# A change to a kernel

A Trainium2 kernel in Tile. Each change is traced through the code before it is run; then its result is given, and at the end why.

## The inputs

From the reference program:

~~~python
D_MODEL = 2048
BATCH = 1
SEQ = 256
DEPTH = 1
DEC_BATCH = 8
DEC_SEQ = 8
PAST_LEN = 2048
PAGE_SIZE = 128
MIX_WIDTH = D_MODEL
S5_WIDTH = MIX_WIDTH // 2
S5_GROUP = 16
S5_GROUPS = S5_WIDTH // S5_GROUP
S5_STATE = 64
RET_WIDTH = MIX_WIDTH - S5_WIDTH
RET_HEADS = 8
RET_HEAD_DIM = RET_WIDTH // RET_HEADS
RET_CHUNK = 128
ROPE_BASE = 10000.0
D_FF = ((8 * D_MODEL + 2) // 3 + 255) // 256 * 256
IN_WIDTH = S5_WIDTH + 4 * RET_WIDTH
NORM_EPS = 1e-6
kernel_name = "hybrid_s5_retention_decode_step"
_drawn_inputs = setup_inputs
def setup_inputs(seed: int = 0) -> dict:
    key = jax.random.key(seed)
    ks = jax.random.split(key, 24)
    nrm = jax.random.normal
    n_idx = jnp.arange(S5_STATE, dtype=jnp.float32)
    return {
        "x_prompt": nrm(ks[0], (BATCH, SEQ, D_MODEL), jnp.float32),
        "x_sample": nrm(ks[1], (DEC_BATCH, DEC_SEQ, D_MODEL), jnp.float32),
        "state_s5_re": 0.5 * nrm(ks[2], (DEPTH, DEC_BATCH, S5_GROUPS, S5_STATE), jnp.float32),
        "state_s5_im": 0.5 * nrm(ks[3], (DEPTH, DEC_BATCH, S5_GROUPS, S5_STATE), jnp.float32),
        "state_ret": 0.5 * nrm(ks[4], (DEPTH, DEC_BATCH, RET_HEADS, RET_HEAD_DIM, RET_HEAD_DIM), jnp.float32),
        "norm_mix": 1.0 + 0.02 * nrm(ks[5], (DEPTH, D_MODEL), jnp.float32),
        "w_in": nrm(ks[6], (DEPTH, D_MODEL, IN_WIDTH), jnp.float32) * D_MODEL ** -0.5,
        "s5_lambda_re": -0.5 + 0.01 * nrm(ks[7], (DEPTH, S5_GROUPS, S5_STATE), jnp.float32),
        "s5_lambda_im": math.pi * n_idx + 0.01 * nrm(ks[8], (DEPTH, S5_GROUPS, S5_STATE), jnp.float32),
        "s5_log_step": jax.random.uniform(ks[9], (DEPTH, S5_GROUPS), jnp.float32,
                                          minval=math.log(1e-3), maxval=math.log(1e-1)),
        "s5_b_re": nrm(ks[10], (DEPTH, S5_GROUPS, S5_STATE, S5_GROUP), jnp.float32) * (2 * S5_GROUP) ** -0.5,
        "s5_b_im": nrm(ks[11], (DEPTH, S5_GROUPS, S5_STATE, S5_GROUP), jnp.float32) * (2 * S5_GROUP) ** -0.5,
        "s5_c_re": 0.5 * nrm(ks[12], (DEPTH, S5_GROUPS, S5_GROUP, S5_STATE), jnp.float32),
        "s5_c_im": 0.5 * nrm(ks[13], (DEPTH, S5_GROUPS, S5_GROUP, S5_STATE), jnp.float32),
        "s5_d": nrm(ks[14], (DEPTH, S5_WIDTH), jnp.float32),
        "s5_w_glu": nrm(ks[15], (DEPTH, S5_WIDTH, S5_WIDTH), jnp.float32) * S5_WIDTH ** -0.5,
        "s5_b_glu": 0.02 * nrm(ks[16], (DEPTH, S5_WIDTH), jnp.float32),
        "ret_gn_w": 1.0 + 0.02 * nrm(ks[17], (DEPTH, RET_WIDTH), jnp.float32),
        "w_out": nrm(ks[18], (DEPTH, MIX_WIDTH, D_MODEL), jnp.float32) * MIX_WIDTH ** -0.5,
        "norm_ffn": 1.0 + 0.02 * nrm(ks[19], (DEPTH, D_MODEL), jnp.float32),
        "w_ffn_in": nrm(ks[20], (DEPTH, D_MODEL, 2 * D_FF), jnp.float32) * D_MODEL ** -0.5,
        "w_ffn_out": nrm(ks[21], (DEPTH, D_FF, D_MODEL), jnp.float32) * D_FF ** -0.5,
        "norm_final": 1.0 + 0.02 * nrm(ks[22], (D_MODEL,), jnp.float32),
    }
def setup_inputs(seed=0):
    import zlib
    import numpy as np
    out = dict(_drawn_inputs(seed))
    spreads = {}
    factors = {'s5_lambda_re': 18.931,
     's5_b_glu': 28.218,
     'ret_gn_w': 6.929,
     'norm_ffn': 4.316,
     'norm_final': 7.994}
    for name, (base, spread) in spreads.items():
        noise = np.random.default_rng([zlib.crc32(name.encode()), seed]).standard_normal(out[name].shape)
        drawn = base * np.exp(spread * noise) if base else spread * noise
        out[name] = __import__('jax').numpy.asarray(drawn.astype(out[name].dtype))
    for name, factor in factors.items():
        out[name] = (out[name] * factor).astype(out[name].dtype)
    return out
~~~

## The kernel

This version passes the check below. Parts that the changes do not touch are left out, as marked.

~~~python
import heapq
from contextlib import ExitStack
from math import factorial
import numpy as np
import concourse.bass as bass
import concourse.tile as tile
from concourse import mybir
from concourse._compat import with_exitstack
from concourse.masks import make_identity
F32 = mybir.dt.float32
F32R = mybir.dt.float32r
I32 = mybir.dt.int32
AF = mybir.ActivationFunctionType
ALU = mybir.AluOpType
ADD, SUB, MUL = ALU.add, ALU.subtract, ALU.mult
PSUM = bass.MemoryType.PSUM
P = 128
D = 2048
KT = D // P
NP, NB, NS = 256, 8, 8
N = NP + NB * NS
H = 8
DF = 5632
FT = DF // P
FCH = 4
FCT = FT // FCH
EPS = 1e-6
LPAST = 2048
CH = 4
NCP = NP // CH
NC = N // CH
TAIL = ((0, 1), (1, 2), (2, 3), (3, 5), (5, 8), (8, 11))
NPAIR = 32
MAGIC = 12582912.0
WP2 = (4, 3, 3)
PI_PARTS = (3.140625, 9.67502593994140625e-4, 1.509957990978376432e-7)
LN2_PARTS = (0.693359375, -2.12194440e-4)
@with_exitstack
def hybrid_kernel(ctx, tc, xT, w_in, w_out, w_glu, w_fi, w_fo, vecs, s5p, bc, x0,
                  r0, trig, masks, kdec, bmask, gq,
                  yT, s5p_o, s5s_o, rp_o, rs_o):
    nc = tc.nc
    pe, act, dve, pool, sp = nc.tensor, nc.scalar, nc.vector, nc.gpsimd, nc.sync
    cst = ctx.enter_context(tc.tile_pool(name="cst", bufs=1))
    wp = ctx.enter_context(tc.tile_pool(name="wp", bufs=1))
    ps_acc = ctx.enter_context(tc.tile_pool(name="ps_acc", bufs=2, space=PSUM))
    def f(t):
        return t.bitcast(F32)
    ident = cst.tile([P, P], F32, name="ident")
    make_identity(nc, ident)
    ones = cst.tile([P, P], F32, name="ones")
    pool.memset(ones, 1.0)
    vec = cst.tile([P, vecs.shape[1]], F32, name="vec")
    bmk = cst.tile([P, 4], F32, name="bmk")
    kv = cst.tile([P, H, P], F32, name="kv")
# ... lines 56 to 60 left out
    def v(nm, i):
        return vec[:, voff[nm] + i:voff[nm] + i + 1]
# ... lines 63 to 68 left out
    def spawn(gen, delay=0.0):
        clk.n += 1
        heapq.heappush(clk.heap, (clk.now + delay, clk.n, gen))
    def run_due(flush=False):
        while clk.heap and (flush or clk.heap[0][0] <= clk.now):
            t, _, gen = heapq.heappop(clk.heap)
            clk.now = max(clk.now, t)
            try:
                d = next(gen)
            except StopIteration:
                continue
            spawn(gen, d)
    def mm(cost, *a, **k):
        pe.matmul(*a, **k)
        clk.now += cost
    def tr(out, in_):
        m = in_.shape[0]
        pe.transpose(out, in_, ident[:m, :m])
        clk.now += 0.12
    onesr = ones.bitcast(F32R)
    def keep_warm(n):
        pt = ps_acc.tile([P, 512], F32, name="warm_ps", tag="acc", bufs=2)
        for _ in range(n):
            pe.matmul(pt, onesr, onesr.unsqueeze(1).to_broadcast([P, 4, P]), start=True, stop=True)
    wpool = [wp, (3, 3, 3)]
    def wload(src, nk, offset=3000):
        out = []
        with tc.high_priority(offset=offset):
            for k0 in range(0, nk, 8):
                m = min(8, nk - k0)
                raw, hi, lo = (wpool[0].tile([P, 8, P], d, name=n, tag=n, bufs=wpool[1][i])
                               for i, (n, d) in enumerate((("raw", F32), ("hi", F32R), ("lo", F32R))))
                sp.dma_start(raw[:, :m], src[:, k0:k0 + m])
                act.copy(hi[:, :m], raw[:, :m])
                dve.tensor_tensor(lo[:, :m], raw[:, :m], f(hi[:, :m]), SUB)
                out += [(hi[:, i], lo[:, i]) for i in range(m)]
        return out
    def gemm(name, src, nk, xhi, xlo, ps=None, ws=None):
        ws = ws or wload(src, nk)
        if ps is None:
            pt = ps_acc.tile([P, 512], F32, name=name, tag="acc", bufs=2)
            ps = pt[:, :N]
        for k, (hi, lo) in enumerate(ws):
            pe.matmul(ps, hi, xhi[:, k], start=k == 0, stop=False)
            pe.matmul(ps, hi, xlo[:, k], start=False, stop=False)
# ... lines 114 to 118 left out
    def gemm_late(name, src, n0, ks, nk, xhi, xlo):
        ws = [wload(src(n0 + i), nk) for i in range(2)]
        pss = []
        for k0, k1 in ((0, ks), (ks, nk)):
            for i in range(2):
                if not k0:
                    pss.append(ps_acc.tile([P, 512], F32, name=name, tag="acc", bufs=2)[:, :N])
# ... lines 126 to 134 left out
    def ts(out, a, s1, o1, s2=None, o2=None):
        if o2 is None:
            dve.tensor_scalar(out, a, s1, None, o1)
        else:
            dve.tensor_scalar(out, a, s1, s2, o1, o2)
        return out
    def tt(out, a, b, op):
        dve.tensor_tensor(out, a, b, op)
        return out
    def stt(out, a, s, b, o1, o2):
        dve.scalar_tensor_tensor(out, a, s, b, o1, o2)
        return out
    def rsqrt(t, y, tmp):
        ts(y.bitcast(I32), t.bitcast(I32), -0.5, MUL, float(0x1EF759DF), ADD)
        for _ in range(3):
            tt(tmp, y, y, MUL)
            tt(tmp, tmp, t, MUL)
            stt(y, tmp, 1.5, y, ADD, MUL)
    STARTS = (0, 128, 192)
    def rstd_bcast(pool_, acc, ps_of, tag, last=None, dl=5.0, ytok=None):
        def sums(a, name):
            ps = ps_of(name)
            for i, s in enumerate(STARTS):
                mm(0.1, ps[:, i:i + 1], a[:, s:s + P], ones[:, 0:1], start=True, stop=True)
            return ps[:, 0:3]
        ms = pool_.tile([P, 3], F32, name="ms", tag=tag + "ms")
        y = pool_.tile([P, 3], F32, name="ry", tag=tag + "ry")
        if ytok is not None:
            ytok.append(y)
        tmp = pool_.tile([P, 3], F32, name="rt", tag=tag + "rt")
# ... lines 165 to 168 left out
            ts(ms, ps, -0.5 / D, MUL, -0.5 * EPS, ADD)
            if last is not None:
                stt(ms, sums(last(), "ps_l"), -0.5 / D, ms, MUL, ADD)
            if last is not None:
                keep_warm(9)
            rsqrt(ms, y, tmp)
        yield dl
        ps2 = ps_of("ps_r2")
        for i, s in enumerate(STARTS):
            mm(0.22, ps2[:, s:s + P], y[:, i:i + 1].to_broadcast([P, P]), ident, start=True,
               stop=True)
        yield ps2[:, :N]
    retpool = ctx.enter_context(ExitStack())
    s5stack = ExitStack()
    xgstack = ExitStack()
    xg = xgstack.enter_context(tc.tile_pool(name="xg", bufs=1))
    mp = retpool.enter_context(tc.tile_pool(name="mp", bufs=1, side="right"))
    ps_m = retpool.enter_context(tc.tile_pool(name="ps_m", bufs=2, space=PSUM))
    ps_v = retpool.enter_context(tc.tile_pool(name="ps_v", bufs=1, space=PSUM))
    up = retpool.enter_context(tc.tile_pool(name="up", bufs=1, side="right"))
    s5 = s5stack.enter_context(tc.tile_pool(name="s5", bufs=1, side="right"))
    ps_b = s5stack.enter_context(tc.tile_pool(name="ps_b", bufs=1, space=PSUM))
    ps_y = s5stack.enter_context(tc.tile_pool(name="ps_y", bufs=1, space=PSUM))
    def misc(name):
        return ps_m.tile([P, 512], F32, name=name, tag="misc", bufs=2)
    xhi = xg.tile([P, KT, N], F32R, name="xhi")
    xlo = xg.tile([P, KT, N], F32R, name="xlo")
    rbc = mp.tile([P, N], F32, name="rbc")
    rtok = mp.tile([P, 3], F32, name="rtok")
    csr = mp.tile([P, 2, N], F32, name="csr")
    kdc = mp.tile([P, H, 3], F32, name="kdc")
    gqt = mp.tile([P, H, NS], F32, name="gqt")
    retp = mp.tile([P, H, N], F32, name="retp")
    qgs = [mp.tile([P, NB, 32], F32, name=f"qg{i}") for i in range(2)]
    for i in range(2):
        pool.memset(qgs[i], 0.0)
    smp = mp.tile([P, NB, 32], F32, name="smp")
    pool.memset(smp, 0.0)
    u32 = up.tile([P, 8, N], F32, name="u32")
    xrs = [u32[:, 0:4], u32[:, 4:8], retp[:, 0:4], retp[:, 4:8]]
    last_ins = {}
    def split_x(c, i0, i1):
        xr = xrs[c]
        for i in range(i0, i1):
            k = 4 * c + i
            if k == 0 or c == 3 and i % 2:
                ts(xhi[:, k], xr[:, i], v("g_mix", k), MUL)
            else:
                a_ = act.mul(xhi[:, k], xr[:, i], v("g_mix", k))
                last_ins["act"] = a_
            last_ins["dve"] = dve.scalar_tensor_tensor(xlo[:, k], xr[:, i], v("g_mix", k), f(xhi[:, k]), MUL, SUB)
    def square_x():
        for xr in xrs:
            act.activation(xr, xr, AF.Square)
        a = retp[:, 0:4]
        tt(a, a, retp[:, 4:8], ADD)
        tt(u32[:, 0:4], u32[:, 0:4], u32[:, 4:8], ADD)
        tt(a, a, u32[:, 0:4], ADD)
        tt(a[:, 0:2], a[:, 0:2], a[:, 2:4], ADD)
        tt(a[:, 0], a[:, 0], a[:, 1], ADD)
        return a[:, 0]
    NE = 8
    prm = s5.tile([P, 3, NPAIR], F32, name="prm")
    x0t = s5.tile([P, 2, NPAIR, NB], F32, name="x0t")
    tab = s5.tile([P, 2, NPAIR, NCP], F32, name="tab", tag="tab", bufs=1)
    rr = s5.tile([P, NPAIR], F32, name="rr")
    r4 = s5.tile([P, NPAIR], F32, name="r4")
    ff = s5.tile([P, 2, NPAIR], F32, name="ff")
    lp = s5.tile([P, 2, CH, NPAIR], F32, name="lp")
    gp = s5.tile([P, 2, CH - 1, NPAIR], F32, name="gp")
    lpc = s5.tile([P, 8, 2, 8, CH], F32, name="lpc")
    gpc = s5.tile([P, 8, 2, 8, CH], F32, name="gpc")
    ecs = s5.tile([P, 2 * NE, NPAIR], F32, name="ecs")
    lx0 = s5.tile([P, 2, NPAIR, NB], F32, name="lx0")
    endp = s5.tile([P, 2, NPAIR], F32, name="endp")
    ends = s5.tile([P, 2, 2, NPAIR, NB], F32, name="ends")
    d0s = [s5.tile([P, 2, 4, NCP], F32, name=f"d0{i}") for i in range(2)]
    xps = [s5.tile([P, 2, 4, NC], F32, name=f"xp{i}") for i in range(2)]
    cls_ = [s5.tile([P, 2, 4, CH + 1, 32], F32, name=f"cl{i}") for i in range(2)]
    bl = s5.tile([P, 8, CH, 32], F32, name="bl")
    kbd = s5.tile([P, CH, P], F32, name="kbd")
    for t_ in (*d0s, *xps, bl, kbd):
        pool.memset(t_, 0.0)
    scr = [None, 0]
    def newscr(i):
        scr[0] = cls_[i].rearrange("p r j t h -> p (r j t h)")
        scr[1] = 0
    def T(shape):
        n = int(np.prod(shape[1:]))
        a = scr[0][:, scr[1]:scr[1] + n]
        scr[1] += n
        if len(shape) == 3:
            a = a.rearrange("p (a b) -> p a b", b=shape[2])
        return a
    def vexp(out, x, shape):
        xc = ts(T(shape), x, -87.0, ALU.max, 88.0, ALU.min)
        n = ts(T(shape), xc, 1.4426950408889634, MUL, MAGIC, ADD)
        n = ts(n, n, MAGIC, SUB)
        r = stt(T(shape), n, -LN2_PARTS[0], xc, MUL, ADD)
        r = stt(r, n, -LN2_PARTS[1], r, MUL, ADD)
        q = T(shape)
        ts(q, r, 1.0 / 5040, MUL, 1.0 / 720, ADD)
        for cf in (1 / 120, 1 / 24, 1 / 6, 0.5, 1.0, 1.0):
# ... lines 272 to 281 left out
    def s5_step():
        newscr(0)
        dt_ = T(sh)
        vexp(dt_, prm[:, 2], sh)
        return dt_
    def s5_params(dt_):
# ... lines 288 to 291 left out
        nn = ts(T(she), ang, float(1 / np.pi), MUL, MAGIC, ADD)
        ts(nn, nn, MAGIC, SUB)
        for part in PI_PARTS:
            stt(ang, nn, -part, ang, MUL, ADD)
        par = ts(T(she), nn, 0.5, MUL, MAGIC, ADD)
        ts(par, par, MAGIC, SUB)
        stt(par, nn, 0.5, par, MUL, SUB)
        tt(par, par, par, MUL)
        ts(par, par, -8.0, MUL, 1.0, ADD)
# ... lines 301 to 304 left out
        for kk in (9, 7, 5, 3, 1):
            tt(q, q, a2, MUL)
            ts(q, q, (1.0 if (kk // 2) % 2 == 0 else -1.0) / factorial(kk), ADD)
        tt(q, q, ang, MUL)
        tt(es[:, 0::3], q, par, MUL)
        q = T(she)
        ts(q, a2, -1.0 / factorial(14), MUL, 1.0 / factorial(12), ADD)
        for kk in (10, 8, 6, 4, 2, 0):
            tt(q, q, a2, MUL)
            ts(q, q, (1.0 if (kk // 2) % 2 == 0 else -1.0) / factorial(kk), ADD)
        tt(ec[:, 0::3], q, par, MUL)
        for l in range(2):
# ... lines 317 to 320 left out
            tt(u2, s_, s_, MUL)
            tt(ec[:, l + 1::3][:, :n], u1, u2, SUB)
            stt(es[:, l + 1::3][:, :n], c_, 2.0, s_, MUL, MUL)
        for g in range(4):
            if g == 0:
                for _ in s5_tables(ec, es, g):
                    pass
            else:
                spawn(s5_tables(ec, es, g), max(0.0, T0 - 40.0 + 2 * PER * g - clk.now))
        newscr(1)
# ... lines 331 to 345 left out
        t4 = tt(T(sh), nr, prm[:, 1], MUL)
        tt(t3, t3, t4, SUB)
        tt(ff[:, 1], t3, rden, MUL)
        r2 = tt(T(sh), rr, rr, MUL)
        tt(r4, r2, r2, MUL)
        def cmul(o, a, b, shape):
            u1, u2 = T(shape), T(shape)
            tt(u1, a[0], b[0], MUL)
            tt(u2, a[1], b[1], MUL)
            tt(o[0], u1, u2, SUB)
            tt(u1, a[0], b[1], MUL)
            tt(u2, a[1], b[0], MUL)
            tt(o[1], u1, u2, ADD)
        def ri(t, i):
            return (t[:, 0, i], t[:, 1, i])
        def rep_(t, n):
            return tuple(t[:, q].unsqueeze(1).to_broadcast([P, n, NPAIR]) for q in range(2))
        cmul(ri(lp, 1), ri(lp, 0), ri(lp, 0), sh)
        cmul(ri(lp, slice(2, 4)), rep_(lp[:, :, 1], 2), ri(lp, slice(0, 2)), [P, 2, NPAIR])
        cmul(ri(gp, slice(0, 3)), rep_(ff, 3), ri(lp, slice(0, 3)), [P, 3, NPAIR])
        newscr(0)
        def b8(a):
            return a.unsqueeze(2).to_broadcast(shx)
        cmul((lx0[:, 0], lx0[:, 1]), (x0t[:, 0], x0t[:, 1]), (b8(lp[:, 0, 3]), b8(lp[:, 1, 3])), shx)
        for t_ in cls_:
            pool.memset(t_, 0.0)
        for q in range(2):
            for d in range(2):
                o = lpc[:, :, q, 4 * d:4 * d + 4]
                act.mul(o, lp[:, q].rearrange("p e (c j) -> p c j e", j=4), -1.0 if d > q else 1.0)
                o = gpc[:, :, q, 4 * d:4 * d + 4]
                act.copy(o[:, :, :, 0], ff[:, q].rearrange("p (c j) -> p c j", j=4))
                act.copy(o[:, :, :, 1:], gp[:, q].rearrange("p e (c j) -> p c j e", j=4))
    def s5_tables(ec, es, g):
        js = slice(8 * g, 8 * g + 8)
        pool.memset(tab[:, 0, js, 0:1], 1.0)
        pool.memset(tab[:, 1, js, 0:1], 0.0)
        m, lev = 1, 2
        while m < NCP:
            shm = [P, 8, m]
            er = ec[:, lev, js].unsqueeze(2)
            ei = es[:, lev, js].unsqueeze(2)
            c0, s0 = tab[:, 0, js, 0:m], tab[:, 1, js, 0:m]
            c1, s1 = tab[:, 0, js, m:2 * m], tab[:, 1, js, m:2 * m]
            if m == 1:
                pool.tensor_copy(c1, er)
                pool.tensor_copy(s1, ei)
            else:
                er, ei = er.to_broadcast(shm), ei.to_broadcast(shm)
                ta = s5.tile([P, 8, 32], F32, name="ta", tag="ta", bufs=1)[:, :, :m]
                pool.tensor_tensor(c1, c0, er, MUL)
                pool.tensor_tensor(ta, s0, ei, MUL)
                pool.tensor_tensor(c1, c1, ta, SUB)
                pool.tensor_tensor(ta, s0, er, MUL)
                pool.tensor_tensor(s1, c0, ei, MUL)
                pool.tensor_tensor(s1, s1, ta, ADD)
            m *= 2
            lev += 1
            yield 2.0 if g else 0.0
    s5_state = {}
    raws = {}
    def load_bc(c):
        if c < 8:
            raws[c] = s5.tile([P, 2, 8, 16], F32, name="raw_bc", tag="raw_bc", bufs=3)
            sp.dma_start(raws[c], bc[:, c])
    def s5_chunk(c):
        load_bc(c + 2)
        js = slice(4 * c, 4 * c + 4)
        cl, xp, d0 = cls_[c % 2], xps[c % 2], d0s[c % 2]
        up_ = s5.tile([P, CH, NC], F32, name="up_", tag="up_", bufs=2)
        act.copy(up_, u32[:, c].rearrange("p (c s) -> p s c", s=CH))
        kst = s5.tile([P, 4, NC], F32, name="kst", tag="kst", bufs=1)
        for j in range(4):
            for e in range(CH):
                sp.dma_start(kst[32 * e:32 * e + 32, j], up_[32 * j:32 * j + 32, CH - 1 - e])
        raw = raws[c]
        for q in range(2):
            for g in range(2):
                act.mul(cl[64 * g:64 * g + 64, q, :, 0, 16 * g:16 * g + 16],
                        raw[64 * g:64 * g + 64, 1, 4 * q:4 * q + 4], 1.0 - 2.0 * q)
        act.copy(d0[:, :, :, 1:], r4[:, js].unsqueeze(1).unsqueeze(3).to_broadcast([P, 2, 4, NCP - 1]))
        shm = [P, 8, CH, 16]
        for w_, pc in ((0, gpc), (1, lpc)):
            m1, m2 = (s5.tile(shm, F32, name=f"m{q}", tag=f"m{q}", bufs=1) for q in range(2))
            b_ = raw[:, w_].unsqueeze(2).to_broadcast(shm)
            tt(m1, b_, pc[:, c, 0].unsqueeze(3).to_broadcast(shm), MUL)
            tt(m2, b_, pc[:, c, 1].unsqueeze(3).to_broadcast(shm), MUL)
            for g in range(2):
                ps_, hs = slice(64 * g, 64 * g + 64), slice(16 * g, 16 * g + 16)
                if w_ == 0:
                    tt(bl[ps_, 0:4, :, hs], m1[ps_, 0:4], m2[ps_, 4:8], SUB)
                    tt(bl[ps_, 4:8, :, hs], m1[ps_, 4:8], m2[ps_, 0:4], ADD)
                else:
                    tt(cl[ps_, 0, :, 1:, hs], m1[ps_, 0:4], m2[ps_, 4:8], SUB)
                    tt(cl[ps_, 1, :, 1:, hs], m1[ps_, 4:8], m2[ps_, 0:4], SUB)
        yield DL["b1"]
        bst = s5.tile([P, 8, P], F32, name="bst", tag="bst", bufs=1)
        for q in range(2):
            pt = misc("pt")
            for i in range(4):
                tr(pt[:, P * i:P * i + P], bl[:, 4 * q + i].rearrange("p e h -> p (e h)"))
            pv = pt.rearrange("p (i s) -> p i s", s=P)
            act.copy(bst[:, 4 * q:4 * q + 4], pv)
        yield DL["k1"]
        pk_ = misc("pk_")
        for q in range(2):
            for j in range(4):
                mm(0.05, pk_[32 * j:32 * j + 32, 0:P], bl[:, 4 * q + j, 0],
                   cl[:, q, j, 0:CH].rearrange("p t h -> p (t h)"), start=q == 0, stop=q == 1,
                   tile_position=(0, 32 * j))
        for j in range(4):
            r = slice(32 * j, 32 * j + 32)
            act.copy(kbd[r, :, r], pk_[r, 0:P].rearrange("p (d h) -> p d h", h=32))
        yield DL["b2"]
        pb = ps_b.tile([P, 2, 512], F32, name="pb", tag="pb", bufs=1)
        for q in range(2):
            for j in range(4):
                o = pb[:, q, NC * j:NC * j + NC]
                i = 4 * q + j
                mm(0.2, o, bst[:, i], kst[:, j], start=True, stop=True)
        pv = pb[:, :, 0:4 * NC].rearrange("p r (j t) -> p r j t", t=NC)
        shr = [P, 2, 4, NCP]
        tb = [tab[:, q, js].unsqueeze(1).to_broadcast(shr) for q in range(2)]
        t = [s5.tile(shr, F32, name=f"t{q}", tag=f"m{q}", bufs=1) for q in range(2)]
        w = s5.tile(shr, F32, name="w", tag="w", bufs=1)
        for q in range(2):
            tt(t[q], pv[:, :, :, 0:NCP], tb[q], MUL)
        psm = pv[:, :, :, NCP:].rearrange("p r j (b q) -> p r j b q", q=2)
        for r in range(2):
            tt(ends[:, 0, r, js], psm[:, r, :, :, 0], lx0[:, r, js], ADD)
            act.copy(ends[:, 1, r, js], psm[:, r, :, :, 1])
        tt(w[:, 0], t[0][:, 0], t[1][:, 1], ADD)
        tt(w[:, 1], t[0][:, 1], t[1][:, 0], SUB)
        wf = w.rearrange("p r j t -> p (r j t)")
        dve.tensor_tensor_scan(wf, d0.rearrange("p r j t -> p (r j t)"), wf, 0.0, MUL, ADD)
        act.copy(endp[:, :, js], w[:, :, :, NCP - 1])
        t = [s5.tile(shr, F32, name=f"v{q}", tag=f"m{q}", bufs=1) for q in range(2)]
        for q in range(2):
            tt(t[q], w, tb[q], MUL)
        tt(xp[:, 0, :, 1:NCP], t[0][:, 0, :, 0:NCP - 1], t[1][:, 1, :, 0:NCP - 1], SUB)
        tt(xp[:, 1, :, 1:NCP], t[0][:, 1, :, 0:NCP - 1], t[1][:, 0, :, 0:NCP - 1], ADD)
        xs = xp[:, :, :, NCP:].rearrange("p r j (b q) -> p r j b q", q=2)
        for r in range(2):
            act.copy(xs[:, r, :, :, 0], x0t[:, r, js])
            act.copy(xs[:, r, :, :, 1], ends[:, 0, r, js])
        yield DL["scan"]
        py = ps_y.tile([P, 512], F32, name="py", tag="y", bufs=1)
        for d in range(CH):
            mm(0.47 * (CH - d) / CH + 0.07, py[:, NC * d:N], kbd[:, d],
               up_[:, 0:CH - d].rearrange("p s c -> p (s c)"), start=d == 0, stop=False)
        yield DL["x"]
        for t in range(CH):
            for q in range(2):
                for j in range(4):
                    r = 32 * j
                    mm(0.04, py[r:r + 32, NC * t:NC * t + NC], cl[:, q, j, t + 1], xp[:, q, j],
                       start=False, stop=t == CH - 1 and q == 1, tile_position=(0, r))
        y1 = s5.tile([P, N], F32, name="y1", tag="up_", bufs=2)
        y2 = s5.tile([P, N], F32, name="y2", tag="kst", bufs=1)
        stt(y1.rearrange("p (c s) -> p c s", s=CH), u32[:, c].rearrange("p (c s) -> p c s", s=CH),
            v("d", c), py[:, 0:N].rearrange("p (s c) -> p c s", c=NC), MUL, ADD)
        act.activation(y2, y1, AF.Square)
        act.activation(y2, y2, AF.Identity, scale=0.044715, bias=ones[:, 0:1])
# ... lines 509 to 511 left out
        if c == 7:
            s5_state["done"] = True
    EVAC = 1500
    GN = 1000
    GAM = [1.0 - 2.0 ** (-5.0 - h) for h in range(H)]
    rot_t = {}
    def rot(ps, name):
        assert rot_t["ready"]
        with tc.high_priority(offset=EVAC):
            return rot_(ps, name)
    def rot_(ps, name):
        sw = mp.tile([P, N], F32, name="sw", tag="sw", bufs=1)
        act.copy(sw[0:64], ps[64:128])
        act.copy(sw[64:128], ps[0:64])
        a = mp.tile([P, N], F32, name=name, tag=name, bufs=1)
        tt(a, ps, csr[:, 0], MUL)
        tt(sw, sw, csr[:, 1], MUL)
        tt(a, a, sw, ADD)
        return a
    def head_k(h, q_, qg, k_, R):
        yield DL["k"]
        pst = misc("pst")
        for i, s in enumerate(STARTS):
            tr(pst[:, P * i:P * i + P], k_[:, s:s + P])
        kd = mp.tile([P, 2, P], F32, name="kd", tag="kd", bufs=1)
        for i in range(2):
            act.mul(kd[:, i], pst[:, P * i:P * i + P], kdc[:, h, i:i + 1])
        act.mul(kv[64:128, h], pst[64:128, 2 * P:3 * P], kdc[64:128, h, 2:3])
        pss = misc("pss")
        mm(0.43, pss[:, 0:256], k_[:, 0:P], q_[:, 0:256], start=True, stop=True)
        mm(0.22, pss[:, 256:384], k_[:, P:256], q_[:, P:256], start=True, stop=True)
        mm(0.22, pss[:, 384:448], k_[:, 192:320], q_[:, 256:320], start=True, stop=True)
        sm = mp.tile([P, 384], F32, name="sm", tag="sm", bufs=1)
        mk = R["mk"]
# ... lines 546 to 550 left out
    def head_v(h, v_, qg, rt, R):
        yield DL["v"]
        pst2 = misc("pst2")
        for i, s in enumerate(STARTS):
            tr(pst2[:, P * i:P * i + P], v_[:, s:s + P])
        vT = mp.tile([P, 3, P], F32, name="vT", tag="vT", bufs=1)
        for i in range(3):
            act.mul(vT[:, i], pst2[:, P * i:P * i + P], rtok[:, i:i + 1])
        act.copy(kv[0:64, h], vT[64:128, 2])
        yield DL["o"]
        kd, sm = R["kd"], R["sm"]
        po = ps_v.tile([P, 4, P], F32, name="po", tag="po", bufs=1)
        mm(0.22, po[:, 0], sm[:, 0:P], vT[:, 0], start=True, stop=True)
        mm(0.22, po[:, 1], sm[:, P:256], vT[:, 0], start=True, stop=False)
        mm(0.22, po[:, 1], sm[:, 256:384], vT[:, 1], start=False, stop=True)
        for g in range(2):
            mm(0.22, po[:, 2 + g], smp[:, 4 * g:4 * g + 4].rearrange("p b t -> p (b t)"), vT[:, 2],
               start=g == 0, stop=False, skip_group_check=True)
        for g in range(2):
            for j in range(4):
                mm(0.06, po[32 * j:32 * j + 32, 2 + g], qg[:, 4 * g + j], rt[:, 4 * g + j], start=False,
                   stop=True, tile_position=(0, 32 * j), skip_group_check=True)
        st = mp.tile([P, 4, 6], F32, name="st", tag="st", bufs=1)
        mv = mp.tile([P, 2, 4], F32, name="mv", tag="mv", bufs=1)
        y = mp.tile([P, 2, 4], F32, name="gy", tag="gy", bufs=1)
# ... lines 576 to 582 left out
        on = mp.tile([P, 4, P], F32, name="on", tag="on", bufs=1)
        for i in range(4):
            act.activation(on[:, i], po[:, i], AF.Identity, scale=y[:, 0, i:i + 1],
                           bias=y[:, 1, i:i + 1])
        psr = misc("psr")
        mm(0.22, psr[:, :P], kd[:, 0], vT[:, 0], start=True, stop=False)
        mm(0.22, psr[:, :P], kd[:, 1], vT[:, 1], start=False, stop=True)
        rp = mp.tile([P, P], F32, name="rp", tag="rp", bufs=1)
        act.copy(rp, psr[:, :P])
        sp.dma_start(rp_o[h], rp)
        yield DL["c"]
        pn = misc("pn")
        for i in range(4):
            tr(pn[:, P * i:P * i + P], on[:, i])
        pairs_ = ((pn[:, 0:NP], retp[:, h, 0:NP], slice(0, NP)),
                  (pn[:, NP:].rearrange("p (b t) -> p b t", t=32)[:, :, 0:NS],
                   retp[:, h, NP:].rearrange("p (b t) -> p b t", t=NS), slice(NP, N)))
        sg = R.get("sgt")
        for i_, o, sl in pairs_:
            if sg is None:
                act.mul(o, i_, v("gn", h))
            else:
                g_ = sg[:, sl]
                if sl.start:
                    g_ = g_.rearrange("p (b t) -> p b t", t=NS)
                stt(o, i_, v("gn", h), g_, MUL, MUL)
        R["gn"] = True
        if sg is not None:
            R["sg"] = True
    def proj(i):
        return gemm("ps_p", w_in[i], KT, xhi, xlo)
    HS = [{} for _ in range(H)]
    def dense_u(c):
        ps = proj(c)
        return ps
    def do_u(c):
        ps = proj(c)
        with tc.high_priority(offset=EVAC):
            tt(u32[:, c], ps, rbc, MUL)
        run_due()
    def do_q(h, ps=None):
        ps = proj(8 + 4 * h) if ps is None else ps
        R = HS[h]
        rt = mp.tile([P, NB, P], F32, name="rt", tag="rt", bufs=1)
        sp.dma_start(rt, r0[h])
        mk = mp.tile([P, 320], F32, name="mk", tag="mk", bufs=2)
        sp.dma_start(mk, masks[h])
        R["mk"] = mk
        q_ = rot(ps, "q_")
# ... lines 632 to 636 left out
    def do_k(h, ps=None):
        ps = proj(9 + 4 * h) if ps is None else ps
        R = HS[h]
        k_ = rot(ps, "k_")
        spawn(head_k(h, R["q_"], R["qg"], k_, R))
        run_due()
    def do_v(h, ps=None):
        ps = proj(10 + 4 * h) if ps is None else ps
        R = HS[h]
        v_ = mp.tile([P, N], F32, name="v_", tag="v_", bufs=1)
        with tc.high_priority(offset=EVAC):
            act.copy(v_, ps)
        spawn(head_v(h, v_, R["qg"], R["rt"], R))
        run_due()
    def sg_mul(h, sg):
        while "gn" not in HS[h]:
            yield 1.0
        if "sg" in HS[h]:
            return
        with tc.high_priority(offset=EVAC):
            tt(retp[:, h], retp[:, h], sg, MUL)
        HS[h]["sg"] = True
    def do_g(h):
        ps = proj(11 + 4 * h)
        sg = mp.tile([P, N], F32, name="sg", tag="sg", bufs=2)
        with tc.high_priority(offset=EVAC):
            tt(sg, ps, rbc, MUL)
        act.activation(sg, sg, AF.Silu)
        HS[h]["sgt"] = sg
        spawn(sg_mul(h, sg))
        run_due()
    DL = dict(b1=14.2, k1=2.2, b2=4.6, scan=15.6, x=2.2, k=5.5, v=6.1,
              o=2.2, u=6.0, c=10.0, n2=1.6, n2b=2.4, nm=7.8)
    T0, PER = 52.6, 34.0
    clk.now = 8.0
    ctx.enter_context(tc.manual_schedule(engines={mybir.EngineType.PE, mybir.EngineType.Pool}))
    warm = cst.tile([P, 1], F32, name="warm")
    act.activation(warm, ones[:, 0:1], AF.Silu)
    ws = [[], []]
    with tc.high_priority(offset=100000):
        with tc.manual_schedule(engines={mybir.EngineType.SP}):
            act.dma_start(vec, vecs)
            k0 = 0
            for b, k1 in enumerate((2, 4, 8, 12, 16)):
                c, q = k0 // 4, slice(k0 % 8, (k1 - 1) % 8 + 1)
                for i in range(2):
                    if k0 % 8 == 0:
                        raw = (wp.tile([P, 8, P], F32, name="raw", tag="raw", bufs=wpool[1][0]) if not c else
                               s5.tile([P, 8, P], F32, name="raw0", tag="bst", bufs=1) if not i else
                               mp.tile([P, 8, P], F32, name="raw1", tag="rt", bufs=1))
                        ws[i].append([raw] + [wp.tile([P, 8, P], F32R, name=n, tag=n, bufs=wpool[1][1])
                                              for n in ("hi", "lo")])
                xs = [slice(0, 1), slice(1, 2)] if not b else [slice(k0 % 4, (k1 - 1) % 4 + 1)]
                for i in range(2):
                    if i < len(xs):
                        sp.dma_start(xrs[c][:, xs[i]], xT[:, 4 * c + xs[i].start:4 * c + xs[i].stop])
                    sp.dma_start(ws[i][-1][0][:, q], w_in[i, :, k0:k1])
                if b == 2:
                    sp.dma_start(prm, s5p)
                for i in range(2):
                    raw, hi, lo = ws[i][-1]
                    if i < len(xs):
                        split_x(c, xs[i].start, xs[i].stop)
                    act.copy(hi[:, q], raw[:, q])
                    last_ins["lo"] = dve.tensor_tensor(lo[:, q], raw[:, q], f(hi[:, q]), SUB)
                k0 = k1
    with tc.issue_after(last_ins["lo"].ins):
        dt_ = s5_step()
    py0 = ps_y.tile([P, 512], F32, name="py0", tag="y", bufs=1)
    pb0 = ps_b.tile([P, 2, 512], F32, name="pb0", tag="pb", bufs=1)
    ps0, ps1 = py0[:, :N], pb0[:, 0, :N]
    keep_warm(8)
    for k0, k1 in ((0, 2), (2, 4), (4, 8), (8, 12), (12, 16)):
        for i, ps in enumerate((ps0, ps1)):
            for k in range(k0, k1):
                hi, lo = (t_[:, k % 8] for t_ in ws[i][k // 8][1:])
                pe.matmul(ps, hi, xhi[:, k], start=k == 0, stop=False)
                pe.matmul(ps, hi, xlo[:, k], start=False, stop=False)
                pe.matmul(ps, lo, xhi[:, k], start=False, stop=k == KT - 1)
                clk.now += 0.4
    with tc.issue_after(last_ins["act"].ins), tc.issue_after(last_ins["dve"].ins):
        accq = square_x()
    for t_, s_ in ((x0t, x0), (csr, trig), (kdc, kdec),
                   (bmk, bmask), (gqt, gq)):
        sp.dma_start(t_, s_)
    for c in range(2):
        load_bc(c)
    s5_params(dt_)
    ytok = []
    rg = rstd_bcast(s5, accq, misc, "n1", ytok=ytok)
    def finish_norm():
        next(rg)
        act.copy(rtok, ytok[0])
        yield 4.5
        rps = next(rg)
        with tc.high_priority(offset=EVAC):
            act.copy(rbc, rps)
            tt(csr[:, 0], csr[:, 0], rbc, MUL)
            tt(csr[:, 1], csr[:, 1], rbc, MUL)
        tt(u32[:, 0], ps0, rbc, MUL)
        tt(u32[:, 1], ps1, rbc, MUL)
        rot_t["ready"] = True
    spawn(finish_norm(), DL["nm"])
    def start_chunk(c):
        def g():
            yield 0.0
            yield from s5_chunk(c)
        spawn(g(), max(0.0, T0 + PER * c - clk.now))
# ... lines 745 to 747 left out
    pk = proj(9)
    pv = gemm("ps_p", w_in[10], KT, xhi, xlo, ps=misc("ps_pv")[:, :N])
    do_q(0, pq)
    do_k(0, pk)
    do_v(0, pv)
    for h in range(H):
        if h:
# ... lines 755 to 765 left out
    xp = ctx.enter_context(tc.tile_pool(name="xp", bufs=1, reuse_waits="tile"))
    x1 = xp.tile([P, KT, N], F32, name="x1")
    for c in range(4):
        sp.dma_start(x1[:, 4 * c:4 * c + 4], xT[:, 4 * c:4 * c + 4])
    def advance():
        clk.now = max(clk.now, clk.heap[0][0])
        run_due()
    while "done" not in s5_state:
        advance()
    def fin(out, src, m, shape):
        u1, u2 = T(shape), T(shape)
        tt(u1, src[0], m[0], MUL)
        tt(u2, src[1], m[1], MUL)
        tt(out[:, 0], u1, u2, SUB)
        tt(u1, src[0], m[1], MUL)
        tt(u2, src[1], m[0], MUL)
        tt(out[:, 1], u1, u2, ADD)
    newscr(1)
    finp = s5.tile([P, 2, NPAIR], F32, name="finp", tag="m0", bufs=1)
    fins = s5.tile([P, 2, NPAIR, NB], F32, name="fins", tag="m1", bufs=1)
    fin(finp.unsqueeze(3), [endp[:, r].unsqueeze(2) for r in range(2)],
        [tab[:, r, :, NCP - 1:] for r in range(2)], [P, NPAIR, 1])
    fin(fins, [ends[:, 0, r] for r in range(2)],
        [lp[:, r, CH - 1].unsqueeze(2).to_broadcast(shx) for r in range(2)], shx)
    tt(fins, fins, ends[:, 1], ADD)
    sp.dma_start(s5p_o, finp)
    sp.dma_start(s5s_o, fins)
    class Cols:
        def __init__(self):
            self.a = []
        def __getitem__(self, i):
            return self.a[i[1]]
    rhi, rlo = Cols(), Cols()
    def split_r(t_, h):
        with tc.high_priority(offset=EVAC):
            act.copy(t_[:, 0], retp[:, h])
            tt(t_[:, 1], retp[:, h], f(t_[:, 0]), SUB)
        rhi.a.append(t_[:, 0])
        rlo.a.append(t_[:, 1])
    r4a = s5.tile([P, 4, 2, N], F32R, name="r4a", tag="tab", bufs=1)
    for h in range(4):
# ... lines 807 to 810 left out
    rpl = rpool.enter_context(tc.tile_pool(name="rpl", bufs=1, reuse_waits="tile"))
    r4b = rpl.tile([P, 4, 2, N], F32R, name="r4b")
# ... lines 813 to 816 left out
    while clk.heap:
        advance()
    s5stack.close()
    gl = ExitStack()
    glp = gl.enter_context(tc.tile_pool(name="glp", bufs=1, side="right", reuse_waits="tile"))
    yhi = glp.tile([P, 8, N], F32R, name="yhi")
    ylo = glp.tile([P, 8, N], F32R, name="ylo")
    for c in range(8):
        act.mul(yhi[:, c], u32[:, c], 0.5)
        stt(ylo[:, c], u32[:, c], 0.5, f(yhi[:, c]), MUL, SUB)
    for n in range(KT):
        if n == 0:
            late = gemm_late("ps_o", lambda n: w_out[n, :, 8:16], 0, 4, 8, rhi, rlo)
        ps = late[n] if n < 2 else gemm("ps_o", w_out[n, :, 8:16], 8, rhi, rlo)
        tt(x1[:, n], x1[:, n], ps, ADD)
    rpool.close()
    zhi = glp.tile([P, 8, N], F32R, name="zhi")
    zlo = glp.tile([P, 8, N], F32R, name="zlo")
    for n in range(8):
        ps = gemm("ps_g", w_glu[n], 8, yhi, ylo)
        sg = glp.tile([P, N], F32, name="sgl", tag="sgl", bufs=2)
# ... lines 838 to 841 left out
    hp = ctx.enter_context(tc.tile_pool(name="hp", bufs=1, reuse_waits="tile"))
    hhi = hp.tile([P, KT, N], F32R, name="hhi")
    hlo = hp.tile([P, KT, N], F32R, name="hlo")
    acc2 = hp.tile([P, N], F32, name="acc2")
    rbc2 = hp.tile([P, N], F32, name="rbc2")
    def square(n, pl):
        s = pl.tile([P, N], F32, name="sqx", tag="sqx", bufs=2)
        act.activation(s, x1[:, n], AF.Square)
        return s
# ... lines 851 to 864 left out
    fp = ctx.enter_context(tc.tile_pool(name="fp", bufs=1, side="right", reuse_waits="tile"))
    ps_n = ctx.enter_context(tc.tile_pool(name="ps_n", bufs=2, space=PSUM))
    def norm_ps(name):
        return ps_n.tile([P, 512], F32, name=name, tag="n", bufs=2)
    def ffn_norm():
        rg = rstd_bcast(hp, acc2, norm_ps, "n2")
        next(rg)
        yield DL["n2b"]
        act.copy(rbc2, next(rg))
    SU = {}
    def states_split():
        kvh, kvl = (wp.tile([P, 8, P], F32R, name=n, tag=n, bufs=3) for n in ("hi", "lo"))
        act.copy(kvh, kv)
        tt(kvl, kv, f(kvh), SUB)
        SU["k"] = [wp.tile([P, 8, P], F32R, name="hi", tag="hi", bufs=3) for _ in range(2)]
        SU["v"] = [wp.tile([P, 8, P], F32R, name="lo", tag="lo", bufs=3) for _ in range(2)]
        for i in range(2):
            for a in range(4):
                d = slice(32 * a, 32 * a + 32)
                sp.dma_start(f(SU["k"][i][d]), f((kvh, kvl)[a // 2][64 + 32 * i:96 + 32 * i]))
                sp.dma_start(f(SU["v"][i][d]), f((kvh, kvl)[a % 2][32 * i:32 * i + 32]))
    def states_load(h):
        rt = wp.tile([P, NB, P], F32, name="raw", tag="raw", bufs=3)
        sp.dma_start(rt, r0[h])
        n = ("hi", "lo")[h % 2]
        vm = wp.tile([P, NB, P], F32R, name=n, tag=n, bufs=3)
        for i in range(2):
            tt(vm[:, 4 * i:4 * i + 4], f(SU["v"][i][:, h]).unsqueeze(1).to_broadcast([P, 4, P]),
               bmk.unsqueeze(2).to_broadcast([P, 4, P]), MUL)
        SU[h] = rt, vm
    def states_add(h):
        rt, vm = SU.pop(h)
        for i in range(2):
            q = slice(4 * i, 4 * i + 4)
            ps = norm_ps("psu")
            pe.matmul(ps, SU["k"][i][:, h], vm[:, q].rearrange("p b e -> p (b e)"), start=True, stop=True)
            stt(rt[:, q], rt[:, q], float(GAM[h] ** NS), ps.rearrange("p (b e) -> p b e", e=P), MUL, ADD)
        sp.dma_start(rs_o[h], rt)
    def ffn_in(c):
        ahi = fp.tile([P, FCT, N], F32R, name="ahi", tag="ahi", bufs=2)
        alo = fp.tile([P, FCT, N], F32R, name="alo", tag="alo", bufs=2)
        for i in range(FCT):
# ... lines 907 to 910 left out
            g = fp.tile([P, N], F32, name="fg", tag="fg", bufs=2)
# ... lines 912 to 916 left out
            u = fp.tile([P, N], F32, name="fu", tag="fu", bufs=2)
# ... lines 918 to 929 left out
    wp2 = ctx.enter_context(tc.tile_pool(name="wp2", bufs=1, reuse_waits="tile"))
    acc3 = fp.tile([P, N], F32, name="acc3")
# ... lines 932 to 967 left out
def _host(inp):
# ... lines 969 to 972 left out
    A = {}
    A["xT"] = c(x.T.reshape(KT, P, N).transpose(1, 0, 2))
    def blk(w):
        k, n = w.shape
        return c(w.reshape(k // P, P, n // P, P).transpose(2, 1, 0, 3))
# ... lines 978 to 989 left out
    def st(a):
        return a.reshape(NPAIR, 2 * 64).T
    ls = np.repeat(g("s5_log_step")[0][:, None], 64, 1)
    A["s5p"] = c(np.stack([st(g("s5_lambda_re")[0]), st(g("s5_lambda_im")[0]), st(ls)], 1))
    def pairs(k, tr):
        a = g(k)[0]
        a = a.transpose(0, 2, 1) if tr else a
        return a.reshape(8, 4, P, 16).transpose(2, 0, 1, 3)
# ... lines 998 to 1004 left out
    pos = np.concatenate([np.arange(NP, dtype=f),
                          np.tile(f(LPAST) + np.arange(NS, dtype=f), NB)])
# ... lines 1007 to 1015 left out
    same = (tt_[None, :] // 8) == (tt_[:, None] // 8)
# ... lines 1017 to 1026 left out
_OUTS = {"yT": (P, KT, N), "s5p_o": (P, 2, NPAIR), "s5s_o": (P, 2, NPAIR, NB),
         "rp_o": (H, P, P), "rs_o": (H, P, NB, P)}
def kernel(**inputs):
    import concourse.bacc as bacc
    from concourse.bass_utils import run_bass_kernel_spmd
    A = _host(inputs)
    nc = bacc.Bacc("TRN2", target_bir_lowering=False, num_devices=1)
    args = [nc.dram_tensor(k, a.shape, F32, kind="ExternalInput").ap() for k, a in A.items()]
    args += [nc.dram_tensor(k, s, F32, kind="ExternalOutput").ap() for k, s in _OUTS.items()]
# ... lines 1036 to 1038 left out
    R = r.results[0]
# ... lines 1040 to 1048 left out
~~~

## The check

Each version is built for the chip and then run in the instruction-level simulator with its race detector on. The run must end, and the outputs must be finite and agree with the reference within bounds. A version can fail by a data race, a semaphore race, a deadlock, NaN or inf, wrong values, a read of memory that it has not written, or a refusal by the build. The simulator fills memory that was never written with NaN and refuses most reads of bytes that still belong to an earlier tile. Tile gives a tile its slot at its first write; tiles of one tag take their slots in the order in which the code first writes them, while other ready work may be reordered; a deadlock over slots is found when the kernel is built. The race detector takes semaphore waits and drains, with what follows from them, as order. Queue order serves between TensorE's matmuls and transposes, except in the row-tile case below; on another engine it does not order a compute instruction's write after an earlier compute instruction's read, whatever the distance. It also counts as data races, when nothing orders them, two engines on one PSUM bank and 32-partition quadrant, reads included; two matmuls from different row tiles of one tiling mode into one bank and quadrant; and two Pool instructions in which different Q7 cores both read or both write the same 16 partitions, the cores being counted from each operand's start partition. A wait on an engine's compute instruction covers its earlier compute instructions. Most reads of SBUF or PSUM bytes last written under another tensor's name are refused, padding included.

## Change 1, to the kernel above

~~~diff
--- before.py
+++ after.py
@@ -187,6 +187,7 @@
     ps_v = retpool.enter_context(tc.tile_pool(name="ps_v", bufs=1, space=PSUM))
     up = retpool.enter_context(tc.tile_pool(name="up", bufs=1, side="right"))
     s5 = s5stack.enter_context(tc.tile_pool(name="s5", bufs=1, side="right"))
+    drm = s5stack.enter_context(tc.tile_pool(name="drm", bufs=2, space=bass.MemoryType.DRAM))
     ps_b = s5stack.enter_context(tc.tile_pool(name="ps_b", bufs=1, space=PSUM))
     ps_y = s5stack.enter_context(tc.tile_pool(name="ps_y", bufs=1, space=PSUM))
     def misc(name):
@@ -245,9 +246,9 @@
     d0s = [s5.tile([P, 2, 4, NCP], F32, name=f"d0{i}") for i in range(2)]
     xps = [s5.tile([P, 2, 4, NC], F32, name=f"xp{i}") for i in range(2)]
     cls_ = [s5.tile([P, 2, 4, CH + 1, 32], F32, name=f"cl{i}") for i in range(2)]
-    bl = s5.tile([P, 8, CH, 32], F32, name="bl")
+    bl0 = s5.tile([P, 2, 2, 2, 32], F32, name="bl0")
     kbd = s5.tile([P, CH, P], F32, name="kbd")
-    for t_ in (*d0s, *xps, bl, kbd):
+    for t_ in (*d0s, *xps, bl0, kbd):
         pool.memset(t_, 0.0)
     scr = [None, 0]
     def newscr(i):
@@ -414,10 +415,12 @@
         cl, xp, d0 = cls_[c % 2], xps[c % 2], d0s[c % 2]
         up_ = s5.tile([P, CH, NC], F32, name="up_", tag="up_", bufs=2)
         act.copy(up_, u32[:, c].rearrange("p (c s) -> p s c", s=CH))
+        via = drm.tile([2, 4, CH, 16, NC], F32, name="via", tag="via", bufs=2)
+        for e in range(CH):
+            sp.dma_start(via[:, :, e].rearrange("p j h c -> (p j) h c"), up_[:, CH - 1 - e])
         kst = s5.tile([P, 4, NC], F32, name="kst", tag="kst", bufs=1)
-        for j in range(4):
-            for e in range(CH):
-                sp.dma_start(kst[32 * e:32 * e + 32, j], up_[32 * j:32 * j + 32, CH - 1 - e])
+        for i in range(2):
+            sp.dma_start(kst[64 * i:64 * i + 64], via[i].rearrange("j e h c -> (e h) j c"))
         raw = raws[c]
         for q in range(2):
             for g in range(2):
@@ -430,27 +433,31 @@
             b_ = raw[:, w_].unsqueeze(2).to_broadcast(shm)
             tt(m1, b_, pc[:, c, 0].unsqueeze(3).to_broadcast(shm), MUL)
             tt(m2, b_, pc[:, c, 1].unsqueeze(3).to_broadcast(shm), MUL)
+            if w_ == 0:
+                bl = s5.tile([P, 2, 2, 2, CH, 16], F32, name="bl", tag="bl", bufs=1)
+                for r, (a, b, op) in enumerate(((m1[:, 0:4], m2[:, 4:8], SUB), (m1[:, 4:8], m2[:, 0:4], ADD))):
+                    a, b = (t_.rearrange("p (u q) e h -> p u q (e h)", q=2) for t_ in (a, b))
+                    tt(bl[:, r].rearrange("p q u e h -> p u q (e h)"), a, b, op)
+                for g in range(2):
+                    ps_ = slice(64 * g, 64 * g + 64)
+                    act.copy(bl0[ps_, :, :, :, 16 * g:16 * g + 16], bl[ps_, :, :, :, 0])
+                continue
             for g in range(2):
                 ps_, hs = slice(64 * g, 64 * g + 64), slice(16 * g, 16 * g + 16)
-                if w_ == 0:
-                    tt(bl[ps_, 0:4, :, hs], m1[ps_, 0:4], m2[ps_, 4:8], SUB)
-                    tt(bl[ps_, 4:8, :, hs], m1[ps_, 4:8], m2[ps_, 0:4], ADD)
-                else:
+                if w_:
                     tt(cl[ps_, 0, :, 1:, hs], m1[ps_, 0:4], m2[ps_, 4:8], SUB)
                     tt(cl[ps_, 1, :, 1:, hs], m1[ps_, 4:8], m2[ps_, 0:4], SUB)
         yield DL["b1"]
-        bst = s5.tile([P, 8, P], F32, name="bst", tag="bst", bufs=1)
-        for q in range(2):
-            pt = misc("pt")
-            for i in range(4):
-                tr(pt[:, P * i:P * i + P], bl[:, 4 * q + i].rearrange("p e h -> p (e h)"))
-            pv = pt.rearrange("p (i s) -> p i s", s=P)
-            act.copy(bst[:, 4 * q:4 * q + 4], pv)
+        bst = s5.tile([P, 8, P], F32, name="bst", tag="bst", bufs=1)[:, 0:4]
+        pt = misc("pt")
+        for i in range(4):
+            tr(pt[:, P * i:P * i + P], bl[:, i // 2, i % 2].rearrange("p u e h -> p (u e h)"))
+        act.copy(bst, pt.rearrange("p (i s) -> p i s", s=P))
         yield DL["k1"]
         pk_ = misc("pk_")
         for q in range(2):
             for j in range(4):
-                mm(0.05, pk_[32 * j:32 * j + 32, 0:P], bl[:, 4 * q + j, 0],
+                mm(0.05, pk_[32 * j:32 * j + 32, 0:P], bl0[:, q, j % 2, j // 2],
                    cl[:, q, j, 0:CH].rearrange("p t h -> p (t h)"), start=q == 0, stop=q == 1,
                    tile_position=(0, 32 * j))
         for j in range(4):
@@ -458,11 +465,14 @@
             act.copy(kbd[r, :, r], pk_[r, 0:P].rearrange("p (d h) -> p d h", h=32))
         yield DL["b2"]
         pb = ps_b.tile([P, 2, 512], F32, name="pb", tag="pb", bufs=1)
-        for q in range(2):
-            for j in range(4):
-                o = pb[:, q, NC * j:NC * j + NC]
-                i = 4 * q + j
-                mm(0.2, o, bst[:, i], kst[:, j], start=True, stop=True)
+        for i in range(4):
+            for u in range(2):
+                r, q = i // 2 ^ u, i % 2
+                j = 2 * u + q
+                for g in range(2):
+                    us, gs = slice(64 * u, 64 * u + 64), slice(64 * g, 64 * g + 64)
+                    mm(0.04, pb[gs, r, NC * j:NC * j + NC], bst[us, 2 * r + q, gs], kst[us, 2 * q + g],
+                       start=True, stop=True, tile_position=(64 * u, 64 * g))
         pv = pb[:, :, 0:4 * NC].rearrange("p r (j t) -> p r j t", t=NC)
         shr = [P, 2, 4, NCP]
         tb = [tab[:, q, js].unsqueeze(1).to_broadcast(shr) for q in range(2)]
~~~

### Trace

1. Hunks in order.
- New DRAM pool `drm`, bufs=2, on `s5stack`.
- Persistent `bl` [P,8,CH,32] is replaced by `bl0` [P,2,2,2,32], which is memset to 0.
- The 16 SBUF-to-SBUF DMAs into `kst` become 4 DMAs `up_` to `via` [2,4,CH,16,NC] and 2 DMAs `via` to `kst`.
- Per-chunk `bl` [P,2,2,2,CH,16], tag "bl", bufs=1. Two `tt` fill it and two `act.copy` move e=0 into `bl0`.
- `bst` is a view [:, 0:4] of tag "bst". One `pt`, 4 transposes and one copy replace two, 8 and two.
- The `pk_` stationary operand becomes `bl0[:, q, j % 2, j // 2]`.
- `pb`: 8 full matmuls become 16 matmuls of 64x64 tiles at `(64 * u, 64 * g)`.

2. Old meaning. NC = 320/4 = 80. `up_` partition is 32j+16g+h (pair j, group g, channel h). Old `bl` partition is 64g+n, with columns 16g+h nonzero for that g only. So `pb[64g+n, r, j]` is the sum over e,h of B[64g+n, r, j, e, h] times `up_[32j+16g+h, 3-e]`.

3. Writes of `via`. `via[:, :, e]` has shape [2,4,16,80], with strides 20480, 5120, 80, 1 elements. Since 20480 = 4·5120, `(p j)` merges into 8 blocks. In element order, partition 16b+h of `up_` goes to block b = 4p+j'. As b = 2j+g and j = 2u+q, p = u and j' = 2q+g. The two sides have shapes [8,16,80] and [128,80], 10240 elements each. Whether `dma_start` accepts different shapes of equal count, the Trainium skill does not say; this stays an open build risk. The SBUF side takes its partitions from dim 0 alone, and dtypes are equal, so SP is a legal issuer.

4. Read of `via`. In `"j e h c -> (e h) j c"` the e stride is 1280 = 16·80, so the merge gives 64 rows. Then `kst[64u+16e+h, 2q+g]` = `up_[32(2u+q)+16g+h, 3-e]`. All four e are written before the read, and i = 0,1 cover all of `kst`. The Trainium skill, "DMA: Bandwidth & Descriptors", warns that one queue does not order a DMA after the one that wrote its source. `via` is a pool tile from `drm.tile(...)`, so Tile places the semaphore wait.

5. `bl` layout. `m1[:, 0:4]` rearranged `(u q)` with q=2 gives j = 2u+q. The output `bl[:, r]` has dims q,u,e,h and is viewed as u,q,(e h), so `bl[p, r, q, u, e, h]` = B[p, r, 2u+q, e, h]. The ops match the old ones: SUB for r=0, ADD for r=1. Three free dims [2,2,64], both inputs start at partition 0. Both r are written on all 128 partitions, so no memset is needed. `continue` skips only the `cl` loop for w_=0; the `m0`/`m1` slots are released after the two `tt`, and w_=1 proceeds.

6. `bl0`. The copy puts `bl[64g+n, r, q, u, 0, h]` in column 16g+h; the other half stays at the memset zero. `bl0[:, q, j % 2, j // 2]` is r = q, pair 2(j//2)+j%2 = j: j=0 gives (0,0), j=1 gives (1,0), j=3 gives (1,1). This equals old `bl[:, 4q+j, 0]`, [128,32]. The next chunk's ACT write follows TensorE's read of the same tile, a cross-engine dependency Tile tracks.

7. `bst`. Transpose i takes `bl[:, i//2, i%2]`, contiguous (u e h) = 2·4·16 = 128 columns. `bst[64u+16e+h, 2r+q, 64g+n]` = B. `pt` is 512 fp32, one bank, fully written before the copy. The upper half of the `bst` tile is never read. One `misc` request goes away per chunk; that lowers the demand on the two slots, and its reader `act.copy` goes with it.

8. Values of `pb`. `bst[us, 2r+q, gs]` is [64,64], `kst[us, 2q+g]` is [64,80], and the contraction over 16e+h reproduces step 2. Precedence: `i // 2 ^ u` is `(i // 2) ^ u`. The row position 64u equals the operands' start partition, the column position 64g the output's. Bank r is `pb[:, r]`, 2 KiB each. Issue list as (i, u: row tile, bank, j), each for g = 0, 1:
- M1,2 (0,0): row 0, bank 0, j=0
- M3,4 (0,1): row 64, bank 1, j=2
- M5,6 (1,0): row 0, bank 0, j=1
- M7,8 (1,1): row 64, bank 1, j=3
- M9,10 (2,0): row 0, bank 1, j=0
- M11,12 (2,1): row 64, bank 0, j=2
- M13,14 (3,0): row 0, bank 1, j=1
- M15,16 (3,1): row 64, bank 0, j=3
All 8 (r,j) and both g are covered once, columns 0 to 319. Each has `start=True, stop=True`, which clears bits but no data, so nothing accumulates wrongly.

9. Do two row tiles meet in one bank and quadrant? For i=0,1 the XOR keeps row 0 in bank 0 and row 64 in bank 1. At i=2 the assignment flips. M7 (row 64, g=0) writes bank 1, partitions 0 to 63, columns 240 to 319. M9 (row 0, g=0) writes bank 1, partitions 0 to 63, columns 0 to 79, two instructions later. M5 (row 0) and M11 (row 64) share bank 0, quadrants 0 and 1; on quadrants 2 and 3, M6/M12 share bank 0 and M8/M10 share bank 1. All are in the 64x64 tiling mode. The Trainium skill, "PSUM — Partial Sum Buffer", states that different row tiles may not access one bank at once, that software must synchronise them, and that different columns of the bank still collide.

10. Does anything order M8 before M9? `pb` is one tile, `ps_b.tile([P, 2, 512], ..., bufs=1)`, and Tile gives two TensorE instructions on one tile's bank queue order only. The check excludes queue order across row tiles. Between M8 and M9 lies no `yield`, drain or other TensorE instruction; `mm` is `pe.matmul` plus a clock update. The waits M9 can carry: `bst`, one ACT copy already awaited by M1; `kst[0:64]`, the DMA already awaited by M1; the `pb` slot release, met at M1. None of these follows from the completion of M5 to M8. The outputs are disjoint in columns. The pair is unordered in chunk 0 and in every later chunk.

11. Remaining places. SBUF: old `bl` 4096 bytes per partition; new `bl` 2048 plus `bl0` 1024, a saving of 1024. PSUM pools are unchanged. The readers `pv`, `psm` follow all 16 writes through the tile's dependencies. Lines 509 to 511 of `s5_chunk` are left out and not relied on.

12. Weighing. Indices, coverage and space trace correctly. The shape mismatch of step 3 is a possible refusal that the printed lines do not settle. The cross-row-tile writes into banks 0 and 1 at the flip from i=1 to i=2 occur on every schedule, as TensorE order is manual. The forecast is a data race on PSUM at M9 of chunk 0.

Verdict before the run: it fails with a data race (chance of passing: 17 in 100).

### Result

The version failed with a data race.

~~~text
PsumBankConflict: PSUM bank conflict (core 0): PE WRITE(pb_1220) and the earlier PE WRITE(pb_1220) both use PSUM bank 6, partitions 0-31, and nothing orders them: the earlier instruction is PE instruction #523 and engine PE is only synchronized with PE instructions through #454. PSUM collision: two Tensor Engine matmuls from different row tiles (stationary operands at SBUF partitions 64 and 0, tiling mode 64x64) write the same PSUM bank quadrant (partitions 0-63 and 0-63) without ordering. The PE array runs different row tiles of one tiling mode concurrently; on trn2 this is NRT error 1004 (PSUM_COLLISION) at 4 or more fp32 columns per matmul and silently wrong sums at 1-2 columns.
Prior Instruction I-1227 :  PE Matmult out=[dt.float32@pb_1220_set+752:[[1024, 64], [1, 80]]] in=[dt.float32@kst_950_set+20640:[[320, 64], [1, 80]], dt.float32@bst_1126_set+65920:[[1024, 64], [1, 64]]] start_tensor_calc=True stop_tensor_calc=True tile_size=(64, 64) tile_position=(64, 0) 
Current Instruction I-1229 :  PE Matmult out=[dt.float32@pb_1220_set+512:[[1024, 64], [1, 80]]] in=[dt.float32@kst_950_set:[[320, 64], [1, 80]], dt.float32@bst_1126_set+256:[[1024, 64], [1, 64]]] start_tensor_calc=True stop_tensor_calc=True tile_size=(64, 64) tile_position=(0, 0) 
~~~

## Trying a fix

Steps 8 to 10 found this fault. Prior I-1227 (`pb`+752, tile (64, 0)) is M7, with bank 1 and j=3. Current I-1229 (`pb`+512, tile (0, 0)) is M9, with bank 1 and j=0. Both write bank 6 on partitions 0-63. A repair must give each row tile its own bank.

~~~diff
--- before.py
+++ after.py
@@ -469,20 +469,22 @@
             for u in range(2):
                 r, q = i // 2 ^ u, i % 2
-                j = 2 * u + q
+                o = NC * (2 * r + q)
                 for g in range(2):
                     us, gs = slice(64 * u, 64 * u + 64), slice(64 * g, 64 * g + 64)
-                    mm(0.04, pb[gs, r, NC * j:NC * j + NC], bst[us, 2 * r + q, gs], kst[us, 2 * q + g],
+                    mm(0.04, pb[gs, u, o:o + NC], bst[us, 2 * r + q, gs], kst[us, 2 * q + g],
                        start=True, stop=True, tile_position=(64 * u, 64 * g))
-        pv = pb[:, :, 0:4 * NC].rearrange("p r (j t) -> p r j t", t=NC)
+        pv = pb[:, :, 0:4 * NC].rearrange("p u (r q t) -> p u r q t", r=2, t=NC)
         shr = [P, 2, 4, NCP]
         tb = [tab[:, q, js].unsqueeze(1).to_broadcast(shr) for q in range(2)]
         t = [s5.tile(shr, F32, name=f"t{q}", tag=f"m{q}", bufs=1) for q in range(2)]
         w = s5.tile(shr, F32, name="w", tag="w", bufs=1)
-        for q in range(2):
-            tt(t[q], pv[:, :, :, 0:NCP], tb[q], MUL)
-        psm = pv[:, :, :, NCP:].rearrange("p r j (b q) -> p r j b q", q=2)
-        for r in range(2):
-            tt(ends[:, 0, r, js], psm[:, r, :, :, 0], lx0[:, r, js], ADD)
-            act.copy(ends[:, 1, r, js], psm[:, r, :, :, 1])
+        for u in range(2):
+            ju = slice(4 * c + 2 * u, 4 * c + 2 * u + 2)
+            for q in range(2):
+                tt(t[q][:, :, 2 * u:2 * u + 2], pv[:, u, :, :, 0:NCP],
+                   tab[:, q, ju].unsqueeze(1).to_broadcast([P, 2, 2, NCP]), MUL)
+            psm = pv[:, u, :, :, NCP:].rearrange("p r q (b s) -> p r q b s", s=2)
+            tt(ends[:, 0, :, ju], psm[:, :, :, :, 0], lx0[:, :, ju], ADD)
+            act.copy(ends[:, 1, :, ju], psm[:, :, :, :, 1])
         tt(w[:, 0], t[0][:, 0], t[1][:, 1], ADD)
         tt(w[:, 1], t[0][:, 1], t[1][:, 0], SUB)
~~~

Row tile 64u now writes only bank u, at columns 80(2r+q), so no two row tiles share a bank and quadrant. Each bank still uses 320 columns. The readers take the pairs j = 2u, 2u+1 per bank, within three free dimensions, and fill all of `t` and `ends`. The risks are a refused view, or a DMA or value fault in later chunks that the first stop hid. Indices and waits otherwise trace, so passing is likely. Chance of passing: 86 in 100.

The patched version passed the check.

The pass confirms the cause: with bank u held by row tile 64u, the conflict is gone and the outputs agree (simulator only, not run on a chip). The patch cures the fault and adds no wait between the matmuls. A bank for each row tile is one repair and not, as was said before the run, the only one: a wait that orders the writes of the two row tiles would also remove the conflict. The 64x64 tiles, `via` and `bl0` all stay. What it gives up is the reading of both banks at once: four multiplies fill `t` instead of two. The printed lines show no other place to mend.

## Why change 1 failed

The rule comes from the PSUM page that step 9 names: different row tiles must not use one bank at once, and software must synchronise them. The original `pb` matmuls spanned all 128 rows, one row tile, so queue order sufficed. By the same page, 80 fp32 columns per matmul would raise error 1004 on a chip when the writes overlap (not run).

The trace in hindsight. Steps 9 and 10 decided it, and they hold: step 9 named the pair in the message, and step 10 showed it unordered. The list of waits in step 10 rested on Tile's behaviour rather than on printed waits, and "synchronized with PE instructions through #454" bears it out. The doubt of step 3 is settled: the build accepted the `via` DMAs between [8,16,80] and [128,80], and the patched version keeps them. The further pairs of step 9 (M5/M11, M6/M12, M8/M10) are not in the message; the patched version does not have them, since each row tile holds one bank.

To carry over. When a matmul is split into row tiles with `tile_position`, list the bank and quadrants of each write over the whole loop, not just within one trip. Among row tiles of one tiling mode, each bank and quadrant must stay with one row tile unless a wait or a drain orders the writes, even where the columns are disjoint.
